# A change to a kernel

A Trainium2 kernel in raw Bass. Each change is traced through the code before it is run; then its result is given, and at the end why.

## The inputs

From the reference program:

~~~python
D_MODEL = 1024
BATCH = 1
SEQ = 512
DEPTH = 2
CHUNK = 64
N_MIXERS = 2
N_LAYERS_A = (DEPTH + 1) // 2
N_LAYERS_B = DEPTH // 2
EPS = 1e-6
DN_HEADS = 8
DN_DK = 128
DN_DV = 128
DN_CONV = 4
DN_QK = DN_HEADS * DN_DK
DN_V = DN_HEADS * DN_DV
DN_CONV_DIM = 2 * DN_QK + DN_V
DN_IN = DN_CONV_DIM + DN_V + 2 * DN_HEADS
SW_HEADS = 16
SW_KV_HEADS = 4
SW_HEAD_DIM = 64
SW_GROUPS = SW_HEADS // SW_KV_HEADS
SW_WINDOW = 128
SW_WINDOW_CHUNKS = SW_WINDOW // CHUNK
SW_IN = (SW_HEADS + 2 * SW_KV_HEADS) * SW_HEAD_DIM
ROPE_THETA = 10000.0
D_FF = 4 * D_MODEL
PLE_DIM = 256
kernel_name = "hybrid_deltanet_swa_sink_encoder"
_drawn_inputs = setup_inputs
def setup_inputs(seed: int = 0) -> dict:
    key = jax.random.key(seed)
    ks = jax.random.split(key, 24)
    f32 = jnp.float32
    nrm = lambda k, shape, scale: jax.random.normal(k, shape, f32) * scale
    return {
        "x": nrm(ks[0], (BATCH, SEQ, D_MODEL), 1.0),
        "p": nrm(ks[1], (DEPTH, BATCH, SEQ, PLE_DIM), 1.0),
        "positions": jax.random.randint(ks[2], (BATCH, 1), 0, 4096, jnp.int32)
                     + jnp.arange(SEQ, dtype=jnp.int32)[None, :],
        "norm_mix": 1.0 + nrm(ks[3], (DEPTH, D_MODEL), 0.02),
        "norm_mlp": 1.0 + nrm(ks[4], (DEPTH, D_MODEL), 0.02),
        "norm_ple": 1.0 + nrm(ks[5], (DEPTH, D_MODEL), 0.02),
        "norm_final": 1.0 + nrm(ks[6], (D_MODEL,), 0.02),
        "dn_w_in": nrm(ks[7], (N_LAYERS_A, D_MODEL, DN_IN), D_MODEL ** -0.5),
        "dn_conv_w": nrm(ks[8], (N_LAYERS_A, DN_CONV, DN_CONV_DIM), DN_CONV ** -0.5),
        "dn_a_log": jnp.log(jax.random.uniform(ks[9], (N_LAYERS_A, DN_HEADS), f32, 1.0, 16.0)),
        "dn_dt_bias": 1.0 + nrm(ks[10], (N_LAYERS_A, DN_HEADS), 0.1),
        "dn_norm_w": 1.0 + nrm(ks[11], (N_LAYERS_A, DN_DV), 0.02),
        "dn_w_out": nrm(ks[12], (N_LAYERS_A, DN_V, D_MODEL), DN_V ** -0.5),
        "sw_w_in": nrm(ks[13], (N_LAYERS_B, D_MODEL, SW_IN), D_MODEL ** -0.5),
        "sw_b_in": nrm(ks[14], (N_LAYERS_B, SW_IN), 0.02),
        "sw_sinks": nrm(ks[15], (N_LAYERS_B, SW_HEADS), 0.5),
        "sw_w_out": nrm(ks[16], (N_LAYERS_B, SW_HEADS * SW_HEAD_DIM, D_MODEL), (SW_HEADS * SW_HEAD_DIM) ** -0.5),
        "sw_b_out": nrm(ks[17], (N_LAYERS_B, D_MODEL), 0.02),
        "mlp_w_up": nrm(ks[18], (DEPTH, D_MODEL, D_FF), D_MODEL ** -0.5),
        "mlp_w_down": nrm(ks[19], (DEPTH, D_FF, D_MODEL), D_FF ** -0.5),
        "ple_w_proj": nrm(ks[20], (DEPTH, PLE_DIM, D_MODEL), PLE_DIM ** -0.5),
        "ple_w_gate": nrm(ks[21], (DEPTH, D_MODEL, D_MODEL), D_MODEL ** -0.5),
    }
def setup_inputs(seed=0):
    import zlib
    import numpy as np
    out = dict(_drawn_inputs(seed))
    spreads = {}
    factors = {'norm_mix': 3.163,
     'norm_mlp': 2.704,
     'norm_ple': 64.0,
     'norm_final': 7.349,
     'dn_dt_bias': 43.844,
     'dn_norm_w': 5.718,
     'sw_b_in': 13.629,
     'sw_sinks': 64.0,
     'sw_b_out': 39.712,
     'dn_a_log': 5.94}
    for name, (base, spread) in spreads.items():
        noise = np.random.default_rng([zlib.crc32(name.encode()), seed]).standard_normal(out[name].shape)
        drawn = base * np.exp(spread * noise) if base else spread * noise
        out[name] = __import__('jax').numpy.asarray(drawn.astype(out[name].dtype))
    for name, factor in factors.items():
        out[name] = (out[name] * factor).astype(out[name].dtype)
    return out
~~~

## The kernel

This version passes the check below. Parts that the changes do not touch are left out, as marked.

~~~python
import math
from contextlib import ExitStack
import numpy as np
import concourse.bass as bass
from concourse import mybir
F32 = mybir.dt.float32
F32R = mybir.dt.float32r
I32 = mybir.dt.int32
ALU = mybir.AluOpType
ACT = mybir.ActivationFunctionType
AX = mybir.AxisListType.X
P = 128
D = 1024
S = 512
KT = D // P
NT = S // P
CH = 64
# ... lines 18 to 21 left out
EARLY = HEADS_A - 2
HD = 64
KVH = 4
GRP = 4
HALF = HD // 2
# ... lines 27 to 32 left out
SCALE = HD ** -0.5
TWO_PI = (6.28125, 0.0019350051879882812, 3.019916050561733e-07)
def hybrid_trunk(nc, x, p, positions, norm_mix, norm_mlp, norm_ple, norm_final,
# ... lines 36 to 39 left out
    with ctx:
        def sb(name, shape, dt=F32):
            return ctx.enter_context(nc.sbuf_tensor(name, shape, dt))
        def sem(name):
            return ctx.enter_context(nc.semaphore(name))
        hT = sb("hT", [P, KT, S])
        aH, aL = sb("aH", [P, KT, S], F32R), sb("aL", [P, KT, S], F32R)
        bH, bL = sb("bH", [P, KT, S], F32R), sb("bL", [P, KT, S], F32R)
        wRaw = sb("wRaw", [P, 2, PW])
        wH, wL = sb("wH", [P, 2, PW], F32R), sb("wL", [P, 2, PW], F32R)
        psum = ctx.enter_context(nc.psum_tensor("psum", [P, 8, S], F32))
        bank = [psum[:, i, :] for i in range(8)]
        ropeC, ropeS = sb("ropeC", [P, S]), sb("ropeS", [P, S])
        ident = sb("ident", [P, P])
        ones = sb("ones", [P, P])
        rBC = sb("rBC", [P, S])
# ... lines 56 to 58 left out
        sqT = sb("sqT", [P, 2, S])
        sqSum = sb("sqSum", [P, S])
# ... lines 61 to 65 left out
        tile_done = sem("tile_done")
# ... lines 67 to 72 left out
        def load_square(sp, n, view):
            s = n % 2
            dst = wRaw[:, s, :].rearrange("p (k n) -> p k n", k=KT)
            for q in range(2):
                sp.dma_start(dst[:, 4 * q:4 * q + 4, :], view[:, 4 * q:4 * q + 4, :]).then_inc(panel_in[s], PANEL_INC // 2)
# ... lines 78 to 89 left out
        def panel_parts(w, slot, n, split):
# ... lines 91 to 93 left out
            if not (isinstance(n, int) and N_SW <= n <= N_SW + GRP):
                return [v]
            order = "p (k f g c) -> p k f g c" if split else "p (k g f c) -> p k f g c"
            v = v.rearrange(order, k=KT, f=2, g=KVH)
            return [v[:, :, f] for f in range(2)]
        def prep_hi(act, n, slot, extra=0):
# ... lines 100 to 104 left out
            last = [nc.scalar.copy(o, r) for o, r in zip(panel_parts(wH, slot, n, True), panel_parts(wRaw, slot, n, False))][-1]
            last.then_inc(panel_hi, 1)
        def prep_lo(dve, n, slot, half=None):
            if isinstance(n, int) and n >= N_END:
                return
            dve.wait_ge(panel_hi, n + 1)
            last = [nc.vector.tensor_tensor(o, r, h_.bitcast(F32), ALU.subtract)
                    for o, r, h_ in zip(*([v if half is None else v[:, half * v.shape[1] // 2:(half + 1) * v.shape[1] // 2]
                                           for v in panel_parts(w, slot, n, w is not wRaw)] for w in (wL, wRaw, wH)))][-1]
            if half != 0:
                last.then_inc(panel_lo, 1)
# ... lines 116 to 122 left out
        R_BK = R_BQ + 2 * GRP
        colsA, colsB = sb("colsA", [P, R_NORMW + 1]), sb("colsB", [P, R_BK + 2])
        sinks = sb("sinks", [P, KVH, GRP])
        vBias = sb("vBias", [P, KVH * HD])
# ... lines 127 to 130 left out
        work = sbd("work", [P, 10, S])
# ... lines 132 to 161 left out
        def consts_sp(sp):
# ... lines 163 to 176 left out
            for j in range(GRP):
                for f in range(2):
                    src = sw_b_in[0, 0:D].rearrange("(g j f i) -> j f g i", g=KVH, j=GRP, f=2)[j:j + 1, f]
                    sp.dma_start(rowsB[R_BQ + 2 * j + f:R_BQ + 2 * j + f + 1, :].rearrange("o (g i) -> o g i", g=KVH), src).then_inc(late_in, 16)
            for f in range(2):
                src = sw_b_in[0, D:D + KVH * HD].rearrange("(o g f i) -> o f g i", o=1, g=KVH, f=2)[:, f]
                sp.dma_start(rowsB[R_BK + f:R_BK + f + 1, :].rearrange("o (g i) -> o g i", g=KVH), src).then_inc(late_in, 16)
            sp.dma_start(sinks[:].rearrange("p g j -> p (g j)"), sw_sinks[0:1, :].to_broadcast([P, KVH * GRP])).then_inc(late_in, 16)
            sp.dma_start(vBias[:], sw_b_in[0:1, D + KVH * HD:].to_broadcast([P, KVH * HD])).then_inc(late_in, 16)
        N_CONST = 16 * (7 + 1 + 3)
        N_LATE = 16 * (2 + 2 * GRP + 2 + 2)
        posI = sbd("posI", [P, NT], I32)
        posF = sbd("posF", [P, NT])
        freq = sbd("freq", [P, HALF])
        ang = sbd("ang", [P, 2, NT, HALF])
        turn = sbd("turn", [P, 2, NT, HALF])
# ... lines 193 to 197 left out
        rope_ok = sem("rope_ok")
        def rope_dve(dve):
# ... lines 200 to 204 left out
            for s_ in range(2):
                v.tensor_tensor(ang[:, s_], posF[:].unsqueeze(2).to_broadcast([P, NT, HALF]),
                                freq[:].unsqueeze(1).to_broadcast([P, NT, HALF]), ALU.mult)
# ... lines 208 to 214 left out
            v.tensor_scalar(turn[:], turn[:], big, None, ALU.subtract)
            dve.drain()
            for part in TWO_PI:
                v.scalar_tensor_tensor(out=ang[:], in0=turn[:], scalar=-part, in1=ang[:], op0=ALU.mult, op1=ALU.add)
# ... lines 219 to 222 left out
        def rope_act(act):
            act.wait_ge(ang_ok, 1)
            for g in range(KVH):
                last = nc.scalar.activation(trig[:, :, :, g * HALF:(g + 1) * HALF], ang[:], ACT.Sin)
            last.then_inc(trig_ok, 1)
        def rope_act2(act):
            act.wait_ge(trig_done, 1)
            nc.scalar.copy(ropeC[:], bank[6])
            nc.scalar.copy(ropeS[:], bank[7]).then_inc(rope_ok, 1)
# ... lines 232 to 238 left out
        def consts_pool(pool):
# ... lines 240 to 252 left out
            for i in range(HALF):
                g.memset(freq[:, i:i + 1], float(np.float32(THETA) ** (-np.float32(2 * i) / np.float32(HD))))
# ... lines 255 to 265 left out
            keep(v, 0, [[-2, CH], [0, 2]], 1)
            keep(v, 0, [[2, CH], [0, 2]], -1)
            keep(v, -1, [[0, CH], [1, 2]], 0)
# ... lines 269 to 313 left out
        def first_tr_act(act):
            act.wait_ge(cols_done, 1)
            nc.scalar.copy(colsA[:], bank[4][:, 0:R_NORMW + 1]).then_inc(cols_ok, 1)
            act.drain()
            for k in range(KT):
                act.wait_ge(x_tr, KT + k + 1)
                nc.scalar.activation(aH[:, k, :], bank[XB[k % 4]], ACT.Copy, scale=gains[:, 0, k:k + 1]).then_inc(x_hi, 1)
# ... lines 321 to 324 left out
        def first_tr_dve(dve):
            dve.wait_ge(cols_ok, 1)
            for k in range(KT):
                dve.wait_ge(x_hi, k + 1)
                nc.vector.scalar_tensor_tensor(out=aL[:, k, :], in0=bank[XB[k % 4]], scalar=gains[:, 0, k:k + 1],
                                               in1=aH[:, k, :].bitcast(F32), op0=ALU.mult, op1=ALU.subtract).then_inc(x_lo, 1)
# ... lines 331 to 344 left out
        def gates_act(act):
            act.wait_ge(const_in, N_CONST)
            nc.scalar.copy(gwH[:], gw[:]).then_inc(gw_hi, 1)
        def gates_act2(act):
            act.wait_ge(gateT_done, 1)
            nc.scalar.copy(kHatT[0:GATE_COLS, :], bank[4][0:GATE_COLS, :]).then_inc(gateT_ok, 1)
            prep_hi(act, 1, 1)
            act.wait_ge(cols_done, 2)
            nc.scalar.copy(colsB[:], bank[7][:, 0:R_BK + 2]).then_inc(cols_ok, 1)
# ... lines 354 to 364 left out
        def gates_dve(dve):
            v = nc.vector
            dve.wait_ge(gw_hi, 1)
            v.tensor_tensor(gwL[:], gw[:], gwH[:].bitcast(F32), ALU.subtract).then_inc(gw_lo, 1)
# ... lines 369 to 399 left out
        def gates_pe(pe):
            pe.wait_ge(gw_lo, 1)
            pe.wait_ge(x_lo, KT)
            for k in range(KT):
                last = product(bank[4][0:GATE_COLS, :], gwH[:, k, :], gwL[:, k, :], aH[:, k, :], aL[:, k, :], k == 0, k == KT - 1)
            last.then_inc(gateT_done, 1)
        def gates_pe2(pe):
            pe.wait_ge(rope_ok, 1)
# ... lines 408 to 427 left out
        inv, decM = t4(xScaled[:, 1, 0:S]), t4(xScaled[:, 1, S:])
        invT, tMask = t4(xScaled[:, 2, 0:S]), t4(xScaled[:, 2, S:])
        solT = [t4(xScaled[:, 3, i * S:(i + 1) * S]) for i in range(2)]
        taps = sbd("taps", [P, CONV, S])
        kDec = [trig[:, i] for i in range(2)]
        vSc = sbd("vSc", [P, 2, NT, P])
        kHatT = sbd("kHatT", [P, S])
# ... lines 435 to 437 left out
        yF = sbd("yF", [P, S])
# ... lines 439 to 446 left out
        NL = len(LEVELS)
# ... lines 448 to 498 left out
        def load_dn(sp, h, j):
            for i in range(2):
                dst = wRaw[:, j, i * D:(i + 1) * D].rearrange("p (k n) -> p k n", k=KT)
                sp.dma_start(dst, dn_in_v[:, :, bass.ds(h * P + (2 * j + i) * D, P)]).then_inc(panel_in[j], PANEL_INC // 2)
# ... lines 503 to 507 left out
        def dn_out_sp(sp):
            for m in range(4):
                n = N_DNOUT + m
                sp.wait_ge(panel_lo, n - 1)
                dst = wRaw[:, n % 2, 0:EARLY * 256].rearrange("p (k n) -> p k n", k=EARLY)
                v = dn_w_out[0][0:EARLY * P, 256 * m:256 * m + 256].rearrange("(k p) n -> p k n", p=P)
                for q in range(2):
                    ks = slice(q * EARLY // 2, (q + 1) * EARLY // 2)
                    sp.dma_start(dst[:, ks, :], v[:, ks, :]).then_inc(panel_in[n % 2], PANEL_INC // 2)
# ... lines 517 to 525 left out
        def project_pe(pe, h, u0, u1, first=False):
            for u in range(u0, u1):
# ... lines 528 to 536 left out
                last = product(bank[b % 2], wH[:, b // 2, c:c + P], wL[:, b // 2, c:c + P],
                               aH[:, k, :], aL[:, k, :], k == 0, k == KT - 1)
                if k == KT - 1:
                    last.then_inc(tile_done, 1)
        def out_early_pe(pe, u0, u1):
            for u in range(u0, u1):
                m, k = u // EARLY, u % EARLY
                n = N_DNOUT + m // 2
                if k == 0:
# ... lines 546 to 549 left out
                    elif m == 1:
# ... lines 551 to 562 left out
        def taps_act(act, h, b, first=False):
# ... lines 564 to 566 left out
            for c in range(CONV):
                last = nc.scalar.activation(taps[:, c, c:S], bank[b % 2][:, 0:S - c], ACT.Copy,
# ... lines 569 to 582 left out
        def silu_dve(dve, h, b, s, reused):
            dve.wait_ge(tanh_ok, 4 * h + (1, 2, 4)[b])
            if reused:
                if b == 0:
                    dve.wait_ge(ws_done, 3 * h - 3)
                elif b == 2:
# ... lines 589 to 612 left out
        def dn_step_pe(pe, b, a, p, s, out0=None):
            done = [0 if out0 is None else out0]
            def fill(n):
# ... lines 616 to 618 left out
                elif out0 is not None:
# ... lines 620 to 759 left out
        def dn_step_act(act, b, a, p, s, n):
# ... lines 761 to 766 left out
            def tail(part):
                if b is None:
                    return
                if part == 0:
                    act.wait_ge(o_ok, 4 * b + 4)
                    c_.activation(oSq, oTok[:], ACT.Square).then_inc(osq_ok, 1)
                else:
                    act.wait_ge(y_ok, b + 1)
                    c_.copy(bH[:, b, :], yF[:]).then_inc(yh_ok, 1)
            def inverse(i):
                act.wait_ge(xtr_done, (NL + 1) * a + i + 1)
                dst = inv if i == 0 else solT[1 - s] if i == NL else invT
                c_.copy(dst, t4(bank[BZ])).then_inc(xtr_ok, 1)
# ... lines 780 to 814 left out
        def dn_step_dve(dve, b, a, p, s, n, reused):
            v = nc.vector
            tt, stt = v.tensor_tensor, v.scalar_tensor_tensor
# ... lines 818 to 829 left out
            def advance(n):
# ... lines 831 to 842 left out
                else:
                    dve.wait_ge(oq_ok, 3 * b + n)
                    tt(oTok[:, n, :], oTok[:, n, :], bank[BO][:, P:2 * P], ALU.add).then_inc(o_ok, 1)
            def tail(part):
                if b is None:
                    return
                if part == 0:
                    tt(os4[:, 1, :], rq[:, s, :], rq[:, s, :], ALU.mult)
# ... lines 851 to 853 left out
                    tt(os4[:, 0, :], os4[:, 0, :], os4[:, 1, :], ALU.mult)
                    dve.drain()
                    v.tensor_scalar(os4[:, 0, :], os4[:, 0, :], 1.0 / (P * P), EPS, ALU.mult, ALU.add).then_inc(os_ok, 1)
                elif part == 1:
# ... lines 858 to 861 left out
                    tt(oTok[:], oTok[:], bc(os4[:, 3, :]), ALU.mult).then_inc(on_ok, 1)
                elif part == 2:
                    dve.wait_ge(otr_done, b + 1)
                    stt(out=yF[:], in0=bank[BS], scalar=normW, in1=zF[s], op0=ALU.mult, op1=ALU.mult).then_inc(y_ok, 1)
                else:
                    dve.wait_ge(yh_ok, b + 1)
                    tt(bL[:, b, :], yF[:], bH[:, b, :].bitcast(F32), ALU.subtract).then_inc(yl_ok, 1)
            def masked(i):
                dve.wait_ge(t_done, NL * a + i + 1)
                tt(tMask, t4(bank[BY]), bm(maskLev[:, i, :]), ALU.mult).then_inc(t_ok, 1)
            def grown(i):
                dve.wait_ge(p_done, NL * a + i + 1)
                tt(inv, inv, t4(bank[BX]), ALU.subtract).then_inc(x_ok, 1)
            if a is None:
# ... lines 876 to 884 left out
                prep_lo(dve, n, n % 2)
# ... lines 886 to 898 left out
            tt(cK[:, a_, :], kc[:, 0, :], hc[:, a_, B_, :], ALU.mult).then_inc(c_ok, 1)
# ... lines 900 to 902 left out
            prep_lo(dve, n, 1, 0)
            dve.wait_ge(decC_ok, a + 1)
            dve.wait_ge(kk_done, a + 1)
            tt(lowT, t4(bank[BZ]), decC, ALU.mult)
            residual(1)
            dve.drain()
            tt(invT, lowT, bm(maskPair[:]), ALU.mult)
            solved(1)
            dve.drain()
            tt(invT, bm(ident[:]), invT, ALU.subtract).then_inc(x1_ok, 1)
            advance(1)
            dve.wait_ge(ktr_done, a + 1)
            tt(kDec[a_], t4(bank[BY]), bc(hc[:, a_, ED_, :]), ALU.mult).then_inc(kd_ok, 1)
            residual(2)
            prep_lo(dve, n, 1, 1)
# ... lines 918 to 922 left out
            tt(attT[a_], t4(bank[BX]), decM, ALU.mult).then_inc(att_ok, 1)
# ... lines 924 to 934 left out
            for i in range(1, NL):
                masked(i)
                if p is not None:
                    if i == 1:
                        silu_dve(dve, p, 0, s, reused)
                    elif i == 4:
                        silu_dve(dve, p, 1, s, reused)
                elif i in (2, 4):
# ... lines 943 to 946 left out
                if i == VTR:
                    dve.wait_ge(vtr_done, a + 1)
                    dve.wait_ge(vs_ok, a + 1)
                    tt(vSc[:, a_], t4(bank[BZ]), bc(kc[:, 1, :]), ALU.mult).then_inc(vs_tok, 1)
# ... lines 951 to 954 left out
                if i in (2, 3):
                    prep_lo(dve, n + 1, 0, i - 2)
            tail(3)
            if p is None:
                out_early_dve(dve, 4)
                prep_lo(dve, n + 2, 1)
# ... lines 961 to 1008 left out
        def dn_dve(dve):
            for b in range(2):
                silu_dve(dve, 0, b, 0, False)
            prep_lo(dve, 2, 0)
# ... lines 1013 to 1035 left out
        acc = sb("acc", [P, KT, S])
        pleT = sb("pleT", [P, KT, S])
# ... lines 1038 to 1042 left out
        pH, pL = sbm("pH", [P, 2, S], F32R), sbm("pL", [P, 2, S], F32R)
        hid = sbm("hid", [P, 2, S])
        hid2 = sbm("hid2", [P, 2, S])
        rSq = sbm("rSq", [P, S])
        diag = sbm("diag", [P, NT, P])
        gA2, gB2 = sbm("gA2", [P, 2, S]), sbm("gB2", [P, 2, S])
# ... lines 1049 to 1058 left out
        n_ok = sem("n_ok")
# ... lines 1060 to 1070 left out
        X_A, X_B = (aH, aL), (bH, bL)
# ... lines 1072 to 1082 left out
        def next_dve(dve, u, m):
# ... lines 1084 to 1086 left out
            nc.vector.scalar_tensor_tensor(out=NEXT[u][1][:, m, :], in0=hT[:, m, :], scalar=gains[:, u + 1, m:m + 1],
                                           in1=NEXT[u][0][:, m, :].bitcast(F32), op0=ALU.mult, op1=ALU.subtract).then_inc(next_lo, 1)
# ... lines 1089 to 1105 left out
        def norm_dve(dve, u):
            dve.wait_ge(n_sum, u + 1)
            if u == 5:
                nc.vector.tensor_reduce(sums5[:], bank[7][:, 0:3 * NT].rearrange("p (t i) -> p t i", i=3), AX, ALU.add)
                dve.drain()
                nc.vector.tensor_scalar(msq[:, 0:NT], sums5[:], 1.0 / D, EPS, ALU.mult, ALU.add).then_inc(n_ms, 1)
                dve.wait_ge(n_r, u + 1)
                return
            nc.vector.tensor_scalar(msq[:, 0:NT], bank[7][:, 0:NT], 1.0 / D, EPS, ALU.mult, ALU.add).then_inc(n_ms, 1)
            dve.wait_ge(n_r, u + 1)
            nc.vector.tensor_tensor(diag[:], ident[:].unsqueeze(1).to_broadcast([P, NT, P]),
                                    rCol.unsqueeze(2).to_broadcast([P, NT, P]), ALU.mult).then_inc(n_diag, 1)
# ... lines 1118 to 1120 left out
        def norm_act(act, u):
            act.wait_ge(n_bc, u + 1)
            nc.scalar.copy(rBC[:], bank[7]).then_inc(n_ok, 1)
        def panel_tile(slot, k, c):
            return slice(k * 256 + c * P, k * 256 + c * P + P)
        def out_pe(pe, n0, u, X, ready):
            for m in range(KT):
# ... lines 1128 to 1132 left out
                for k in range(KT):
                    if m == 0:
                        ready(pe, k)
# ... lines 1136 to 1143 left out
        def out_dve(dve, n0, u, bias):
            for m in range(KT):
                if m % 2 == 0:
                    prep_lo(dve, n0 + m // 2 + 1, (n0 + m // 2 + 1) % 2)
# ... lines 1148 to 1153 left out
        def dn_last_pe(pe):
            pe.wait_ge(panel_lo, N_DNLAST + 1)
            s = N_DNLAST % 2
            def part(m, k):
# ... lines 1158 to 1161 left out
            for m in range(4):
                part(m, 0)
            pe.wait_ge(yl_ok, EARLY + 2)
            for m in range(4):
                part(m, 1).then_inc(tile_done, 1)
            for m in range(4, KT):
                pe.wait_ge(res_ok, m - 3)
                part(m, 0)
                part(m, 1).then_inc(tile_done, 1)
# ... lines 1171 to 1176 left out
        def dn_last_dve(dve):
            prep_lo(dve, N_MLP0, N_MLP0 % 2)
# ... lines 1179 to 1228 left out
        def up_dve(dve, i, g, n0, Y, extra):
            for m in range(KT):
                if m % 2 == 0:
                    prep_lo(dve, n0 + 8 * g + m // 2 + 1, (n0 + m // 2 + 1) % 2)
# ... lines 1233 to 1236 left out
                nc.vector.tensor_tensor(Y[1][:, m, :], hid2[:, m % 2, :], Y[0][:, m, :].bitcast(F32), ALU.subtract).then_inc(hid_lo, 1)
        def down_dve(dve, i, g, n0, u, last, extra):
            for m in range(KT):
                if m % 2 == 0:
                    prep_lo(dve, n0 + 8 * g + 4 + m // 2 + 1, (n0 + m // 2 + 1) % 2)
# ... lines 1242 to 1277 left out
        def mlp_dve(dve, i, n0, u, X, Y):
            extra = tiles_before(n0) - 2 * n0
            up_dve(dve, i, 0, n0, Y, extra)
            norm_dve(dve, u - 1)
# ... lines 1282 to 1288 left out
            dve.wait_ge(n_ok, norms_bc(u - 1))
# ... lines 1290 to 1292 left out
        def norms_bc(u):
            return u + 1
        def mlp_sp(sp, i, n0):
            up, down = mlp_w_up[i], mlp_w_down[i]
            with sp.Fori(0, GROUPS) as g:
# ... lines 1298 to 1304 left out
                for j in range(4):
                    n = n0 + 8 * g + 4 + j
                    sp.wait_ge(panel_lo, n - 1)
                    for q in range(2):
                        v = down[bass.ds(g * D + q * S, S), 256 * j:256 * j + 256].rearrange("(k p) n -> p k n", p=P)
# ... lines 1310 to 1316 left out
                for t in range(NT):
                    last = nc.tensor.transpose(bank[2 + c][:, rng(t)], pTok[:, t, rng(c)], ident[:])
                last.then_inc(ptr_done, 1)
        def ple_in_act(act, i):
            for c in range(2):
                act.wait_ge(ptr_done, 2 * i + c + 1)
                nc.scalar.copy(pH[:, c, :], bank[2 + c]).then_inc(p_hi, 1)
        def ple_in_dve(dve, i):
            for c in range(2):
                dve.wait_ge(p_hi, 2 * i + c + 1)
                nc.vector.tensor_tensor(pL[:, c, :], bank[2 + c], pH[:, c, :].bitcast(F32), ALU.subtract).then_inc(p_lo, 1)
        def ple_pe(pe, i, n0, u, X):
            pe.wait_ge(panel_lo, n0 + 1)
            pe.wait_ge(p_lo, 2 * i + 2)
            for m in range(KT):
                if m >= 4:
                    pe.wait_ge(ple_ok, 8 * i + m - 3)
                for k in range(2):
                    c = slice(k * D + m * P, k * D + m * P + P)
                    last = product(bank[m % 4], wH[:, n0 % 2, c], wL[:, n0 % 2, c], pH[:, k, :], pL[:, k, :], k == 0, k == 1)
                last.then_inc(tile_done, 1)
            norm_pe_sum(pe, u - 1)
            for m in range(KT):
                n = n0 + 1 + m // 2
                if m % 2 == 0:
                    pe.wait_ge(panel_lo, n + 1)
                if m >= 2:
                    pe.wait_ge(gate_in, 8 * i + m - 1)
                for k in range(KT):
                    if m == 0:
                        pe.wait_ge(next_lo, 8 * u - 8 + k + 1)
                    c = panel_tile(0, k, m % 2)
                    last = product(bank[4 + m % 2], wH[:, n % 2, c], wL[:, n % 2, c], X[0][:, k, :], X[1][:, k, :], k == 0, k == KT - 1)
                last.then_inc(tile_done, 1)
                if m == 0:
                    norm_pe_bc(pe, u - 1)
        def ple_act(act, i, n0, u):
            for m in range(KT):
                if m == 4:
                    prep_hi(act, n0 + 1, (n0 + 1) % 2)
                act.wait_ge(tile_done, tiles_before(n0) + m + 1)
                nc.scalar.copy(pleT[:, m, :], bank[m % 4]).then_inc(ple_ok, 1)
            norm_act(act, u - 1)
            for m in range(KT):
                if m % 2 == 0:
                    prep_hi(act, n0 + 2 + m // 2, (n0 + 2 + m // 2) % 2)
                act.wait_ge(gate_in, 8 * i + m + 1)
                nc.scalar.activation(gB2[:, m % 2, :], gA2[:, m % 2, :], ACT.Tanh, scale=0.5).then_inc(gate_th, 1)
                if m:
                    next_act(act, u, m - 1)
            next_act(act, u, KT - 1)
        def ple_dve(dve, i, n0, u):
            prep_lo(dve, n0 + 1, (n0 + 1) % 2)
            norm_dve(dve, u - 1)
            def finish(m):
                dve.wait_ge(gate_th, 8 * i + m + 1)
                dve.wait_ge(ple_ok, 8 * i + m + 1)
                nc.vector.scalar_tensor_tensor(out=pleT[:, m, :], in0=gB2[:, m % 2, :], scalar=1.0, in1=pleT[:, m, :],
                                               op0=ALU.add, op1=ALU.mult)
                dve.drain()
                nc.vector.scalar_tensor_tensor(out=hT[:, m, :], in0=pleT[:, m, :], scalar=0.5, in1=hT[:, m, :],
                                               op0=ALU.mult, op1=ALU.add).then_inc(res_ok, 1)
            for m in range(KT):
                if m % 2 == 0:
                    prep_lo(dve, n0 + 2 + m // 2, (n0 + 2 + m // 2) % 2)
                dve.wait_ge(tile_done, tiles_before(n0 + 1) + m + 1)
                if m == 0:
                    dve.wait_ge(n_ok, norms_bc(u - 1))
                nc.vector.tensor_tensor(gA2[:, m % 2, :], bank[4 + m % 2], rBC[:], ALU.mult).then_inc(gate_in, 1)
                finish(m)
                if m:
                    next_dve(dve, u, m - 1)
            next_dve(dve, u, KT - 1)
        def ple_sp(sp, i, n0):
            v = ple_w_proj[i].rearrange("(k p) n -> p k n", p=P)
            dst = wRaw[:, n0 % 2, :].rearrange("p (k n) -> p k n", k=2)
            sp.wait_ge(panel_lo, n0 - 1)
            for q in range(2):
                sp.dma_start(dst[:, q, :], v[:, q, :]).then_inc(panel_in[n0 % 2], PANEL_INC // 2)
            for j in range(4):
# ... lines 1397 to 1403 stand in the diff
        vT = pleT[:, 0:2, :].rearrange("p a b -> p (a b)").rearrange("p (t c) -> p t c", t=NT)
        vMix = pleT[:, 2:4, :].rearrange("p a b -> p (a b)").rearrange("p (t c) -> p t c", t=NT)
        probs = [acc[:, i, :].rearrange("p (e k) -> p e k", e=GRP) for i in range(2)]
        probsT = [acc[:, 4 + i, :] for i in range(2)]
        t1, t2, rot = pleT[:, 2, :], pleT[:, 3, :], [pleT[:, 4 + i, :] for i in range(4)]
        mxs = sqSum[:, 0:12 * GRP].rearrange("p (s a j) -> p s a j", s=2, a=6)
        qk_t = sem("qk_t")
# ... lines 1411 to 1420 stand in the diff
        mx_ok = sem("mx_ok")
        ex_ok = sem("ex_ok")
        pr_ok = sem("pr_ok")
        ptr2_done = sem("ptr2_done")
        pt_ok = [sem("pt_ok0"), sem("pt_ok1")]
        vm_ok = sem("vm_ok")
        pv_done = sem("pv_done")
        o_hi = sem("o_hi")
        o_lo = sem("o_lo")
        ATB = NT * KVH
        def load_rotary(sp, j):
            n = N_SW + 1 + j
            v = sw_w_in[0][:, 0:D].rearrange("(k p) (g j c) -> p j g k c", p=P, g=KVH, j=GRP)
            dst = wRaw[:, n % 2, :].rearrange("p (k g c) -> p k g c", k=KT, g=KVH)
            for g in range(KVH):
                sp.dma_start(dst[:, :, g], v[:, j, g]).then_inc(panel_in[n % 2], PANEL_INC // KVH)
        def load_mixer_out(sp, j):
            n = N_SWOUT + j
            dst = wRaw[:, n % 2, :].rearrange("p (a j n) -> p a j n", a=2, j=GRP)
            src = sw_w_out[0][:, 256 * j:256 * j + 256].rearrange("(a r j d) n -> a r d j n", a=2, r=2, j=GRP)
# ... lines 1441 to 1460 stand in the diff
                if 1 <= j <= GRP:
# ... lines 1462 to 1475 stand in the diff
        def att_pe(pe, u, X):
            n0 = N_SW
            for j in range(GRP + 1):
                n = n0 + j
                pe.wait_ge(panel_lo, n + 1)
                for f in range(2):
                    if j:
                        pe.wait_ge(qk_t, 2 * j - 1 + f)
                    for k in range(KT):
                        if j == 0 and f == 0:
                            pe.wait_ge(next_lo, 8 * u - 8 + k + 1)
                        wv = [w[:, n % 2, panel_tile(0, k, f)] for w in (wH, wL)]
                        last = product(bank[f], wv[0], wv[1], X[0][:, k, :], X[1][:, k, :], k == 0, k == KT - 1)
                    last.then_inc(tile_done, 1)
                    if j == 0 and f == 0:
                        norm_pe_sum(pe, u - 1)
                if j == 0:
                    norm_pe_bc(pe, u - 1)
            n = n0 + GRP + 1
            pe.wait_ge(panel_lo, n + 1)
            for t in range(NT):
                for k in range(KT):
                    w = [w_[:, n % 2, k * 256:(k + 1) * 256] for w_ in (wH, wL)]
                    o = bank[2 + t // 2][:, (t % 2) * 256:(t % 2) * 256 + 256]
                    nc.tensor.matmul(o, X[0][:, k, rng(t)], w[0], start=(k == 0), stop=False)
                    nc.tensor.matmul(o, X[1][:, k, rng(t)], w[0], start=False, stop=False)
# ... lines 1502 to 1514 stand in the diff
                rows = slice((g // 2) * HD, (g // 2 + 1) * HD)
# ... lines 1516 to 1528 stand in the diff
                if g % 2 == 0 and i >= 4:
                    pe.wait_ge(o_lo, i // 2 - 1)
                o = bank[6 + i // 2 % 2][(g % 2) * HD:(g % 2 + 1) * HD]
                d = slice(g * HD, (g + 1) * HD)
                if t:
                    pe.wait_ge(vm_ok, t)
                    nc.tensor.matmul(o[:, 0:2 * P], vMix[:, t, d], probsT[i % 2][:, 0:2 * P], start=True, stop=True)
# ... lines 1536 to 1547 stand in the diff
                for e in range(GRP):
                    nk = P if t or e >= 2 else CH
                    last = nc.tensor.transpose(bank[4 + i % 2][0:nk, rng(e)], probs[i % 2][:, e, 0:nk], ident[:])
                last.then_inc(ptr2_done, 1)
                if i:
                    values(i - 1)
# ... lines 1554 to 1570 stand in the diff
                act.wait_ge(mx_ok, i + 1)
                if i >= 2:
                    act.wait_ge(ptr2_done, i - 1)
                for e in range(GRP):
                    nk = P if t or e >= 2 else CH
                    last = a_.activation(probs[i % 2][:, e, 0:nk], bank[i % 4][:, e * P:e * P + nk], ACT.Exp, bias=mx[:, 3, e:e + 1],
                                         scale=SCALE, accum_out=mx[:, 4, e:e + 1])
                last.then_inc(sc_read, 1)
                a_.activation(mx[:, 5, :], mx[:, 2, :], ACT.Exp).then_inc(ex_ok, 1)
            def keep(i):
                act.wait_ge(ptr2_done, i + 1)
                if i < KVH:
                    a_.copy(probsT[i % 2][0:CH, 0:2 * P], bank[4 + i % 2][0:CH, 0:2 * P])
                    a_.copy(probsT[i % 2][:, 2 * P:], bank[4 + i % 2][:, 2 * P:]).then_inc(pt_ok[0], 1)
                else:
                    a_.copy(probsT[i % 2], bank[4 + i % 2]).then_inc(pt_ok[0], 1)
            def out_hi(i):
                t, g = i // KVH, i % KVH
                if g % 2:
                    act.wait_ge(pv_done, i + 1)
                    a = g // 2
                    a_.copy(O[0][:, GRP * a:GRP * a + GRP, rng(t)].rearrange("p j (c q) -> p j c q", c=2),
                            bank[6 + i // 2 % 2].rearrange("p (c j q) -> p j c q", c=2, j=GRP)).then_inc(o_hi, 1)
            exps(0)
            for i in range(ATB):
                if i + 1 < ATB:
                    exps(i + 1)
                if i % 2 == 0:
                    keep(i)
                if i >= 2:
                    out_hi(i - 2)
                if i == KVH:
                    prep_hi(act, N_SWOUT, N_SWOUT % 2)
            for i in range(ATB - 2, ATB):
                out_hi(i)
        def att_dve(dve, u, O):
# ... lines 1607 to 1624 stand in the diff
                    dve.wait_ge(qk_lo, 2 * j)
                st(out=rot[0], in0=t1, scalar=b1, in1=ropeC[:], op0=ALU.add, op1=ALU.mult)
                st(out=rot[1], in0=t2, scalar=b2, in1=ropeS[:], op0=ALU.add, op1=ALU.mult)
                st(out=rot[2], in0=t2, scalar=b2, in1=ropeC[:], op0=ALU.add, op1=ALU.mult)
                st(out=rot[3], in0=t1, scalar=b1, in1=ropeS[:], op0=ALU.add, op1=ALU.mult)
                dve.drain()
                tt(rot[0], rot[0], rot[1], ALU.subtract).then_inc(qk_r, 1)
# ... lines 1632 to 1640 stand in the diff
                    v.tensor_copy(sinks2[rows, :, c, :], sinks[rows].rearrange("p g (b r) -> p g b r", r=2)[:, :, :, a])
            for t in range(NT):
                dve.wait_ge(tile_done, tiles_before(n0 + GRP + 1) + t // 2 + 1)
                st(out=vT[:, t, :], in0=bank[2 + t // 2][:, (t % 2) * 256:(t % 2) * 256 + 256], scalar=rCol[:, t:t + 1],
                   in1=vBias[:], op0=ALU.mult, op1=ALU.add).then_inc(v_ok, 1)
            def maxima(i):
                t, g, mx = i // KVH, i % KVH, mxs[:, i % 2]
                dve.wait_ge(sc_done, i + 1)
                src = bank[i % 4].rearrange("p (e k) -> p e k", e=GRP)
                if t:
                    v.tensor_reduce(mx[:, 0, :], src, AX, ALU.max)
                else:
                    v.tensor_reduce(mx[:, 0, 0:2], src[:, 0:2, 0:CH], AX, ALU.max)
                    v.tensor_reduce(mx[:, 0, 2:4], src[:, 2:4], AX, ALU.max)
                dve.drain()
                st(out=mx[:, 1, :], in0=mx[:, 0, :], scalar=SCALE, in1=sinks2[:, g].rearrange("p c b -> p (c b)"), op0=ALU.mult, op1=ALU.max)
                dve.drain()
                tt(mx[:, 2, :], sinks2[:, g].rearrange("p c b -> p (c b)"), mx[:, 1, :], ALU.subtract)
                v.tensor_scalar(mx[:, 3, :], mx[:, 1, :], -1.0, None, ALU.mult).then_inc(mx_ok, 1)
            def out_lo(i):
                t, g = i // KVH, i % KVH
                if g % 2:
                    a = g // 2
                    dve.wait_ge(o_hi, i // 2 + 1)
                    hi, lo = (o[:, GRP * a:GRP * a + GRP, rng(t)].rearrange("p j (c q) -> p j c q", c=2) for o in O)
                    tt(lo, bank[6 + i // 2 % 2].rearrange("p (c j q) -> p j c q", c=2, j=GRP), hi.bitcast(F32), ALU.subtract).then_inc(o_lo, 1)
            maxima(0)
            maxima(1)
            for i in range(ATB):
                mx = mxs[:, i % 2]
                dve.wait_ge(ex_ok, i + 1)
                tt(mx[:, 0, :], mx[:, 4, :], mx[:, 5, :], ALU.add)
                dve.drain()
                v.reciprocal(mx[:, 1, :], mx[:, 0, :])
                dve.drain()
                if i < KVH:
                    tt(probs[i % 2][:, 0:2, 0:CH], probs[i % 2][:, 0:2, 0:CH], mx[:, 1, 0:2].unsqueeze(2).to_broadcast([P, 2, CH]), ALU.mult)
                    tt(probs[i % 2][:, 2:4], probs[i % 2][:, 2:4], mx[:, 1, 2:4].unsqueeze(2).to_broadcast([P, 2, P]), ALU.mult).then_inc(pr_ok, 1)
                else:
                    tt(probs[i % 2], probs[i % 2], mx[:, 1, :].unsqueeze(2).to_broadcast([P, GRP, P]), ALU.mult).then_inc(pr_ok, 1)
                if i + 2 < ATB:
                    dve.drain()
                    maxima(i + 2)
                if i % 2:
                    dve.wait_ge(ptr2_done, i + 1)
                    if i < KVH:
                        v.tensor_copy(probsT[1][0:CH, 0:2 * P], bank[5][0:CH, 0:2 * P])
                        v.tensor_copy(probsT[1][:, 2 * P:], bank[5][:, 2 * P:]).then_inc(pt_ok[1], 1)
                    else:
                        v.tensor_copy(probsT[1], bank[5]).then_inc(pt_ok[1], 1)
                if i >= 2:
                    out_lo(i - 2)
                if i == KVH:
                    prep_lo(dve, N_SWOUT, N_SWOUT % 2)
            for i in range(ATB - 2, ATB):
                out_lo(i)
        def att_pool(pool):
            for t in range(1, NT):
                pool.wait_ge(v_ok, t + 1)
                nc.gpsimd.tensor_copy(vMix[0:CH, t, :], vT[0:CH, t, :])
                nc.gpsimd.tensor_copy(vMix[CH:P, t, :], vT[CH:P, t - 1, :]).then_inc(vm_ok, 1)
        out_v = out[0]
        ftr_done = sem("ftr_done")
        fout_ok = [sem("fout_ok0"), sem("fout_ok1")]
        def final_pe(pe):
            def part(src, i):
                for t in range(NT):
                    last = nc.tensor.matmul(bank[7][:, 3 * t + i:3 * t + i + 1], src[:, rng(t)], ones[:, 0:1], start=True, stop=True)
                return last
            def turn_back(i):
                t, hf = i // 2, i % 2
                if i >= 6:
                    pe.wait_ge(fout_ok[i % 2], 1)
                for k in range(4):
                    last = nc.tensor.transpose(bank[i % 6][:, rng(k)], acc[:, 4 * hf + k, rng(t)], ident[:])
                last.then_inc(ftr_done, 1)
            pe.wait_ge(sq_used, 8 * 5 + 6)
            part(sqSum, 0)
            pe.wait_ge(sq_done, 8 * 5 + 7)
            part(sqT[:, 0, :], 1)
            pe.wait_ge(sq_done, 8 * 5 + 8)
            part(sqT[:, 1, :], 2).then_inc(n_sum, 1)
# ... lines 1723 to 1734 left out
        def final_sp(sp):
            for i in range(2 * NT):
                t, hf = i // 2, i % 2
                sp.wait_ge(fout_ok[hf], t + 1)
                sp.dma_start(out_v[t * P:(t + 1) * P, hf * S:(hf + 1) * S], pleT[:, i, :]).then_inc(out_done, 16)
# ... lines 1740 to 1787 left out
        def _(dve):
# ... lines 1789 to 1794 left out
            prep_lo(dve, 0, 0)
            gates_dve2(dve)
            prep_lo(dve, 1, 1)
# ... lines 1798 to 1805 left out
            norm_dve(dve, 5)
# ... lines 1807 to 1824 left out
def kernel(**inputs):
# ... lines 1826 to 1835 left out
    args.append(nc.dram_tensor("out_0", (1, S, D), F32, kind="ExternalOutput").ap())
# ... lines 1837 to 1839 left out
~~~

## The check

Each version is built for the chip and then run in the instruction-level simulator with its race detector on. The run must end, and the outputs must be finite and agree with the reference within bounds. A version can fail by a data race, a semaphore race, a deadlock, NaN or inf, wrong values, a read of memory that it has not written, or a refusal by the build. The simulator fills memory that was never written with NaN and refuses most reads of bytes that still belong to an earlier tile.

## Change 1, to the kernel above

~~~diff
--- before.py
+++ after.py
@@ -1397,7 +1397,16 @@
                 sp.wait_ge(panel_lo, n0 + j)
                 load_square(sp, n0 + 1 + j, square_panel(ple_w_gate[i], 0, 256 * j))
         mlp_mem.close()
-        qkHi, qkLo = [[a[:, 2 * i:2 * i + 2, :] for i in range(4)] for a in (aH, aL)]
+        def stack_parts(a):
+            rows = [a[:, 2 * i:2 * i + 2, :].rearrange("p a b -> p (a b)") for i in range(4)]
+            return [[rows[0][:, f * S:(f + 1) * S] for f in range(2)], rows[1:3], [rows[3], rows[0]]]
+        qkHi, qkLo = stack_parts(aH), stack_parts(aL)
+        def placed(parts, j, f):
+            if j == 0:
+                return parts[0][f].rearrange("p (o m c) -> p m o c", o=2, c=CH)
+            return parts[1 + (j - 1) // 2][f].rearrange("p (n r c) -> p n r c", r=2, c=CH)[:, :, (j - 1) % 2]
+        def by_chunk(rows, j):
+            return rows.rearrange("p (m o c) -> p m o c", o=2, c=CH) if j == 0 else rows.rearrange("p (n c) -> p n c", c=CH)
         qS = sb("qS", [P, 2, 2, 2, S // CH, 2, CH], F32R)
         kS = sb("kS", [P, 4 * S + 2 * P], F32R)
         sinks2 = sb("sinks2", [P, KVH, 2, 2])
@@ -1411,10 +1420,9 @@
         qk_r = sem("qk_r")
         qk_hi = sem("qk_hi")
         qk_lo = sem("qk_lo")
-        hi_moved = [sem("hi_moved0"), sem("hi_moved1")]
-        lo_moved = [sem("lo_moved0"), sem("lo_moved1")]
-        k_hi_moved = [sem("k_hi_moved0"), sem("k_hi_moved1")]
-        k_lo_moved = [sem("k_lo_moved0"), sem("k_lo_moved1")]
+        hi_moved = [sem("k_hi_moved"), sem("qa_hi_moved"), sem("qb_hi_moved")]
+        lo_moved = [sem("k_lo_moved"), sem("qa_lo_moved"), sem("qb_lo_moved")]
+        MOVED = 16 * 2 * KVH
         v_ok = sem("v_ok")
         sc_done = sem("sc_done")
         sc_read = sem("sc_read")
@@ -1441,20 +1449,18 @@
             for a in range(2):
                 for r in range(2):
                     sp.dma_start(dst[r * HD:(r + 1) * HD, a], src[a, r]).then_inc(panel_in[n % 2], PANEL_INC // 4)
-        def stack(queue, j, f, i):
-            ready, part, moved = ((qk_hi, qkHi, hi_moved if j else k_hi_moved), (qk_lo, qkLo, lo_moved if j else k_lo_moved))[i]
-            queue.wait_ge(ready, 2 * j + f + 1)
-            for g in range(KVH):
-                src = part[j % 4][g * HALF:(g + 1) * HALF, f, :].bitcast(F32)
-                r = (g // 2) * HD + f * HALF
-                if j:
-                    dst = qS[r:r + HALF, (j - 1) // 2, g % 2, i, :, (j - 1) % 2, :]
-                    queue.dma_start(dst.bitcast(F32), src.rearrange("p (n c) -> p n c", c=CH)).then_inc(moved[f], 16)
-                    continue
-                c0 = (2 * (g % 2) + i) * S
-                for odd in range(2):
-                    dst = kS[r:r + HALF, c0 + odd * S // 2:c0 + (odd + 1) * S // 2].rearrange("p (m c) -> p m c", c=CH)
-                    queue.dma_start(dst.bitcast(F32), src.rearrange("p (m o c) -> p m o c", o=2, c=CH)[:, :, odd]).then_inc(moved[f], 16)
+        def stack(queue, w, i):
+            ready, part, moved = ((qk_hi, qkHi, hi_moved), (qk_lo, qkLo, lo_moved))[i]
+            for f in range(2):
+                queue.wait_ge(ready, 4 * w + f + 1)
+                for g in range(KVH):
+                    src = part[w][f][g * HALF:(g + 1) * HALF].bitcast(F32)
+                    r = (g // 2) * HD + f * HALF
+                    if w:
+                        dst = qS[r:r + HALF, w - 1, g % 2, i].rearrange("p n r c -> p (n r c)")
+                    else:
+                        dst = kS[r:r + HALF, (2 * (g % 2) + i) * S:(2 * (g % 2) + i + 1) * S]
+                    queue.dma_start(dst.bitcast(F32), src).then_inc(moved[w], 16)
         def att_sp(sp):
             for j in range(GRP + 2):
                 sp.wait_ge(panel_lo, N_SW + j - 1)
@@ -1462,14 +1468,10 @@
                     load_rotary(sp, j - 1)
                 else:
                     load_square(sp, N_SW + j, square_panel(sw_w_in[0], 0, D + (256 if j else 0)))
-                if j in (2, 3):
-                    stack(sp, 0, j - 2, 0)
-                elif j >= 4:
-                    for f in range(2):
-                        stack(sp, j - 3, f, 0)
-            for j in range(3, GRP + 1):
-                for f in range(2):
-                    stack(sp, j, f, 0)
+                if j == GRP:
+                    stack(sp, 0, 0)
+            stack(sp, 1, 0)
+            stack(sp, 2, 0)
             for j in range(4):
                 sp.wait_ge(panel_lo, N_SWOUT + j - 1)
                 load_mixer_out(sp, j)
@@ -1502,13 +1504,7 @@
                     last = nc.tensor.matmul(o, X[0][:, k, rng(t)], w[1], start=False, stop=(k == KT - 1))
                 if t % 2:
                     last.then_inc(tile_done, 1)
-            for f in range(2):
-                pe.wait_ge(k_hi_moved[f], 16 * KVH * 2)
-                pe.wait_ge(k_lo_moved[f], 16 * KVH * 2)
-                pe.wait_ge(hi_moved[f], 16 * KVH * GRP)
-                pe.wait_ge(lo_moved[f], 16 * KVH * GRP)
-            pe.wait_ge(v_ok, NT)
-            def scores(i):
+            def scores(i, heads=range(2)):
                 t, g = i // KVH, i % KVH
                 if i >= 4:
                     pe.wait_ge(sc_read, i - 3)
@@ -1516,13 +1512,14 @@
                 for c in range(2):
                     apart = S // 2 if c else S // 2 - CH
                     nk = 2 if c or t else 1
-                    for jp in range(2):
+                    for jp in heads:
                         o = bank[i % 4][:, (2 * c + jp) * P:(2 * c + jp) * P + nk * CH].rearrange("p (a k) -> p a k", a=nk)
                         q = [qS[rows, jp, g % 2, part, 2 * t + c].rearrange("p r c -> p (r c)") for part in range(2)]
                         k = [kS[rows, (2 * (g % 2) + part) * S + t * CH:(2 * (g % 2) + part) * S + t * CH + 2 * apart]
                              .rearrange("p (a k) -> p a k", a=2)[:, 0:nk, 0:CH] for part in range(2)]
                         last = product(o, q[0], q[1], k[0], k[1], True, True)
-                last.then_inc(sc_done, 1)
+                if 1 in heads:
+                    last.then_inc(sc_done, 1)
             def values(i):
                 t, g = i // KVH, i % KVH
                 pe.wait_ge(pt_ok[i % 2], i // 2 + 1)
@@ -1536,12 +1533,21 @@
                 else:
                     nc.tensor.matmul(o[:, 0:2 * P], vT[0:CH, 0, d], probsT[i % 2][0:CH, 0:2 * P], start=True, stop=True)
                 nc.tensor.matmul(o[:, 2 * P:4 * P], vT[:, t, d], probsT[i % 2][:, 2 * P:4 * P], start=True, stop=True).then_inc(pv_done, 1)
-            scores(0)
-            scores(1)
+            for w in range(2):
+                pe.wait_ge(hi_moved[w], MOVED)
+                pe.wait_ge(lo_moved[w], MOVED)
+            for i in range(4):
+                if i == 2:
+                    pe.wait_ge(v_ok, NT)
+                scores(i, [0])
+            pe.wait_ge(hi_moved[2], MOVED)
+            pe.wait_ge(lo_moved[2], MOVED)
+            scores(0, [1])
+            scores(1, [1])
             for i in range(ATB):
                 t = i // KVH
                 if i + 2 < ATB:
-                    scores(i + 2)
+                    scores(i + 2, [1] if i < 2 else range(2))
                 pe.wait_ge(pr_ok, i + 1)
                 if i >= 2:
                     pe.wait_ge(pt_ok[i % 2], i // 2)
@@ -1554,17 +1560,22 @@
             values(ATB - 1)
         def att_act(act, u, O):
             n0 = N_SW
+            def upper(j):
+                for f in range(2):
+                    act.wait_ge(qk_r, 2 * j + f + 1)
+                    if j == 3 and f:
+                        act.wait_ge(hi_moved[0], MOVED)
+                    nc.scalar.copy(placed(qkHi, j, f), by_chunk(rot[2 * f], j)).then_inc(qk_hi, 1)
             for j in range(GRP + 1):
                 prep_hi(act, n0 + j + 1, (n0 + j + 1) % 2)
                 if j == 0:
                     norm_act(act, u - 1)
-                for f in range(2):
-                    act.wait_ge(qk_r, 2 * j + f + 1)
-                    if j >= 4:
-                        act.wait_ge(k_hi_moved[f], 16 * KVH * 2)
-                    nc.scalar.copy(qkHi[j % 4][:, f, :], rot[2 * f]).then_inc(qk_hi, 1)
-                for f in range(2):
-                    stack(act, j, f, 1)
+                if j in (2, 4):
+                    stack(act, j // 2 - 1, 1)
+                if j:
+                    upper(j - 1)
+            upper(GRP)
+            stack(act, 2, 1)
             a_ = nc.scalar
             def exps(i):
                 t, mx = i // KVH, mxs[:, i % 2]
@@ -1607,18 +1618,18 @@
             v = nc.vector
             n0 = N_SW
             tt, st = v.tensor_tensor, v.scalar_tensor_tensor
+            prep_lo(dve, n0 + 1, (n0 + 1) % 2)
+            norm_dve(dve, u - 1)
+            dve.wait_ge(n_ok, norms_bc(u - 1))
+            dve.wait_ge(rope_ok, 1)
             for j in range(GRP + 1):
-                prep_lo(dve, n0 + j + 1, (n0 + j + 1) % 2)
-                if j == 0:
-                    norm_dve(dve, u - 1)
                 dve.drain()
-                if j == 0:
-                    dve.wait_ge(n_ok, norms_bc(u - 1))
-                    dve.wait_ge(rope_ok, 1)
                 r0 = R_BQ + 2 * (j - 1) if j else R_BK
                 for f, tf in enumerate((t1, t2)):
                     dve.wait_ge(tile_done, tiles_before(n0 + j) + f + 1)
                     tt(tf, bank[f], rBC[:], ALU.mult).then_inc(qk_t, 1)
+                if j < GRP:
+                    prep_lo(dve, n0 + j + 2, (n0 + j + 2) % 2)
                 dve.drain()
                 b1, b2 = colsB[:, r0:r0 + 1], colsB[:, r0 + 1:r0 + 2]
                 if j:
@@ -1632,9 +1643,9 @@
                 tt(rot[2], rot[2], rot[3], ALU.add).then_inc(qk_r, 1)
                 for f in range(2):
                     dve.wait_ge(qk_hi, 2 * j + f + 1)
-                    if j >= 4:
-                        dve.wait_ge(k_lo_moved[f], 16 * KVH * 2)
-                    tt(qkLo[j % 4][:, f, :], rot[2 * f], qkHi[j % 4][:, f, :].bitcast(F32), ALU.subtract).then_inc(qk_lo, 1)
+                    if j == 3 and f:
+                        dve.wait_ge(lo_moved[0], MOVED)
+                    tt(placed(qkLo, j, f), by_chunk(rot[2 * f], j), placed(qkHi, j, f).bitcast(F32), ALU.subtract).then_inc(qk_lo, 1)
             for a in range(2):
                 rows = slice(a * CH, (a + 1) * CH)
                 for c in range(2):
~~~

### Trace

1. The diff in order.
 - Views: `qkHi, qkLo` become packed rows over aH/aL, with writers addressed by `placed` and `by_chunk`.
 - Semaphores: `hi_moved`, `lo_moved` become three each (k, qa, qb), and `MOVED = 16*2*KVH` = 128.
 - `stack(queue, w, i)` moves a whole row set per DMA, on SP for hi and ACT for lo.
 - `att_sp`: stacks at j == 4, then w = 1, 2 after the loop.
 - `att_pe`: the waits are split; `scores` takes `heads`, and the first four half-scores are issued early.
 - `att_act`: `upper(j-1)` lags one panel, with stacks between.
 - `att_dve`: `prep_lo` moves one panel ahead, and norm and rope waits leave the loop.

2. Views. rows[i] is aH[:, 2i:2i+2, :] flattened, 1024 columns. parts[0][f] = rows[0][:, f*512:(f+1)*512]; parts[1] = [rows[1], rows[2]]; parts[2] = [rows[3], rows[0]]. `placed` for j=0 splits 512 columns as (o=2, m=4, c=64) permuted to m o c. `by_chunk(rot, 0)` is (m o c). Both have shape [P,4,2,64], so column o*256+m*64+c holds source chunk 2m+o. The old kS target `c0 + odd*S//2 + m*64` received chunk 2m+odd, the same layout. For j=1..4 the index is 1+(j-1)//2 = 1,1,2,2, and the 1024 columns split (n=8, r=2, c=64), taken at r=(j-1)%2, giving [P,8,64]. `by_chunk` gives [P,8,64]. The qS row at `[r, w-1, g%2, i]` is [n=8, 2, 64] flat in n, r, c, with jp = w-1 = (j-1)//2 and r = (j-1)%2, as the old code had. Layout matches.

3. DMA legality. The source spans 32 partitions at g*32, the destination 32 at r = (g//2)*64+f*32. The k span is 512 columns, the q span 1024. f32r is bitcast to F32 on both sides, so there is no cast. Each w counts 2 f × 4 g × 16 = 128 = MOVED for both hi and lo. Contiguous runs only, so the descriptor count is small.

4. Ready count in `stack`: `4*w + f + 1`. qk_hi is incremented per (j, f) in order as 2j+f+1. For w=0 and f: 1 and 2, which is j=0, f. For w=1, f: 5, 6, which is j=2, f; this implies j=1 (counts 3, 4) finished too, both halves r of that f. For w=2, f: 9, 10, which is j=4, f. The rows used are [f], written by j=3 f and j=4 f. ACT completes its own copies in FIFO order and each increments on completion, so the thresholds cover both writers.

5. Overwrites in aH/aL. rows[0] holds k (f=0 in the first half, f=1 in the second) and is overwritten first by j=3, f=1, with r=0 columns across all of rows[0]. The guard `if j == 3 and f: act.wait_ge(hi_moved[0], MOVED)` precedes it; j=4 f=1 comes later on the same engine. On DVE `if j == 3 and f: dve.wait_ge(lo_moved[0], MOVED)` does the same for aL. The lo subtraction reads `placed(qkHi, j, f)` after the hi copy. The k hi region is also read by DVE's lo at j=0: DVE lo j=0 must precede ACT's upper(3) f=1. Upper(3) waits qk_r 8, which DVE raises after its j=0 lo, with drains between. Ordered.

6. Is aH/aL free when written at all? X is read by the projection in att_pe. Which X feeds sw? `out_pe` and `X` at the call are left out; qkHi sat in aH in the passing kernel at all columns (part j%4 covers rows 0..3) and was written as early as j=0, while X[0] is read through the V panel. So X must be bH/bL, and the footprint is unchanged. Att outputs O also: out_hi writes O[0]. If O were aH, then stacked source reads would matter: PE waited on every move before values in both versions, and out_hi needs pv_done after that. O = aH would be covered by the hi_moved[2] wait that precedes scores(0,[1]).

7. rot reuse. ACT reads rot[2f] in upper(j); DVE next writes rot[0] at j+1 after `qk_hi` 2j+f+1 was waited for both f. This wait remains. rot[2] is likewise covered. t1/t2 (pleT 2, 3) are DVE-only. Does DVE's loop `if j: dve.wait_ge(qk_lo, 2 * j)` need its own lo increments only; it does.

8. PSUM bank[0], bank[1] in the early part: tile_done of j, PE waits qk_t 2j-1+f before rewriting bank f. Early `scores(i,[0])` write bank 0..3. Banks 0, 1 last held the j=4 projection, read by DVE's qk_t 9, 10. PE now begins after hi_moved[0], hi_moved[1], lo_moved[0], lo_moved[1]. Does that imply DVE read j=4's banks? hi_moved[1] needs qk_hi 6, lo_moved[1] qk_lo 6, only j=2. ACT issues stack lo w=1 at its own j==4 iteration, after `prep_hi(n0+5)`, which is before upper(3). DVE at qk_lo 6 has finished j=2 only; reading banks 0, 1 for j=4 occurs at DVE's j=4. The question is whether anything else on PE orders it.
 PE's V projection: before it, PE waits `panel_lo, n+1` with n = N_SW+5. The new DVE order puts prep_lo(n0+j+2) for j=3 → n0+5 in DVE's j=3 iteration, right after `tt` for j=3 (qk_t 7, 8) and before j=4's tt. So panel_lo N_SW+6 gives no order over j=4's bank reads. The previous order called prep_lo(n0+5) at the head of j=4, also before, but the removed waits `hi_moved` 16*KVH*4 closed it then.
 Remaining on PE before scores(0,[0]): the V panel writes banks 2, 3, no wait seen on qk_t. The v_ok wait comes only at i == 2. So scores(0,[0]) writes bank[0] at columns 0..127 (c=0) and 2P.. (c=1), while DVE's j=4 `tt(tf, bank[f], rBC)` may be reading it. Nothing printed closes it for banks 0 and 1. `last.then_inc(sc_done)` is irrelevant.

9. Does any data path reach j=4 indirectly? DVE j=4 tt needs tile_done 10 of the group, raised by PE's j=4, f=1 before V. DVE must first finish j=3: its lo at f=1 waits `lo_moved[0]` and `qk_hi` 8, which needs ACT upper(3), which comes after ACT's stack(1,1). PE needs qk_t 8 for its j=4. The two chains, DMA completion of w=1 and DVE's rotary j=3 then j=4, run unordered from qk_lo 6. DVE at j=3 has to do tt, tt, prep_lo of a panel, six more ops and waits; PE does 16 k-steps plus the V projection of 4 tiles meanwhile. In timing DVE will often be first, but the unseen lines 1502-1514 in the diff are those shown, with no qk_t wait. Lines before the V panel's `for t` are fully printed in att_pe: only `pe.wait_ge(panel_lo, n + 1)`.

10. Correction check on the V panel wait: panel_lo n+1 = N_SW+6 means prep_lo for panels through N_SW+5. In new order, panel N_SW+5 is prepared in j=3. Banks 0, 1 reads of j=4 follow on DVE, and j=4's tile_done itself is what they wait for, PE's preceding group. Confirmed unordered in program terms, unless the semaphores of step 8 are met late.

11. Remaining places. v_ok NT before i=2 protects banks 2, 3, and v_ok follows all of DVE's j=4 and sinks work, so only i=0, 1 are exposed. Deadlock: ACT's j=4 stack(1,1) waits qk_lo 6, raised by DVE after upper(2), which ACT issued at j=3; satisfied. ACT prep_hi(n0+2) at j=1 precedes upper(0); DVE j=0 prep_lo(n0+2) waits panel_hi n0+3, which needs ACT's j=1 prep_hi, before upper(0): no cycle. At j=3 DVE prep_lo(n0+5) needs ACT's j=4 prep_hi(n0+5), before stack; fine. SP at j=4 waits panel_lo N_SW+3, then stack w=0: satisfied. wH slot reuse rests on left-out prep_hi lines.

12. Forecast: layout, counts and the aH/aL reuse close. The exposed access is PE's write of banks 0 and 1 in scores(0,[0]) and scores(1,[0]) against DVE's j=4 reads, where the removed full-count waits carried the order. The race detector should report an unordered PSUM access; a deadlock or wrong layout looks unlikely.

Verdict before the run: it fails with a data race (chance of passing: 14 in 100).

### Result

The version failed with a data race.

~~~text
PsumBankConflict: PSUM bank conflict (core 0): PE WRITE(psum) and the earlier DVE READ(psum) both use PSUM bank 0, partitions 0-31, and nothing orders them: the earlier instruction is DVE instruction #763 and engine PE is only synchronized with DVE instructions through #754.
Prior Instruction I-3927 : DVE TensorTensor wait:S[tile_done]>=137 out=[dt.float32@pleT_set+1024:[[4096, 128], [1, 512]]] in=[dt.float32@psum_set:[[4096, 128], [1, 512]], dt.float32@rBC_set:[[512, 128], [1, 512]]] op=AluOpType.mult  update:S[qk_t]++1
Current Instruction I-8236 :  PE Matmult wait:S[qa_lo_moved]>=128 out=[dt.float32@psum_set:[[4096, 128], [1, 64]]] in=[dt.float32r@kS_set:[[2304, 64], [1, 64]], dt.float32r@qS_set:[[8192, 64], [1, 128]]] start_tensor_calc=True stop_tensor_calc=False tile_size=(64, 128) tile_position=(0, 0) 
~~~

## Trying a fix

Step 8 found it: DVE #763 is j=4's `tt` into `t1`, nine instructions after #754, the j=3 `prep_lo` seen through `panel_lo`; I-8236 opens `scores(0, [0])` on bank 0. PE must wait for `qk_t` 10, which covers both banks.

~~~diff
--- before.py
+++ after.py
@@ -1534,4 +1534,5 @@
                     nc.tensor.matmul(o[:, 0:2 * P], vT[0:CH, 0, d], probsT[i % 2][0:CH, 0:2 * P], start=True, stop=True)
                 nc.tensor.matmul(o[:, 2 * P:4 * P], vT[:, t, d], probsT[i % 2][:, 2 * P:4 * P], start=True, stop=True).then_inc(pv_done, 1)
+            pe.wait_ge(qk_t, 2 * GRP + 2)
             for w in range(2):
                 pe.wait_ge(hi_moved[w], MOVED)
~~~

`qk_t` rises once for each `tt` that reads bank 0 or 1, ten in all, so the wait orders both last reads before the early scores. Banks 2 and 3 stay behind `v_ok`. The producers need only PE's j=4 tiles, issued earlier, so no cycle arises. The early scores keep their place before the `hi_moved[2]` wait. The remaining risk is a second race hidden behind the first, perhaps in the stacked rows or panel slots. Chance of passing: 88 in 100.

The patched version passed the check.

The pass confirms that `qk_t` at 10 orders both j = 4 reads before the early scores, in the simulator; the patched version was not run on a chip. It cures the fault. Beyond the needed order it gives up only the overlap of `scores(0, [0])` with the read of bank 1: bank 0 alone needs 9, so by the code waits of 9 before `scores(0, [0])` and 10 before `scores(1, [0])` would also do; that was not run. The try's "need only PE's j=4 tiles" is too short: the j = 4 `tt` reads also stand behind DVE's j = 3 waits, on `panel_hi`, `qk_hi` 8 and `lo_moved[0]` among others, but none of these needs the early scores.

## Why change 1 failed

The rule is the check's: a PE write and a DVE read of one bank and quadrant need an order. The passing kernel had it from `hi_moved[f]` and `lo_moved[f]` at 256 and `v_ok` at NT. The Trainium skill's PSUM page agrees: the hardware neither arbitrates nor stalls, and raises `PSUM_COLLISION`. A run on the chip could get wrong data when the two overlap; the version was not run there.

The trace in hindsight. The forecast was right, and step 8 decided it.

False in step 8: "columns 0..127 (c=0)". At t = 0, c = 0, nk is 1, so jp = 0 writes 64 columns, 0..63.

False in step 9: "tile_done 10 of the group" for the j = 4 `tt`. Bank 0's read waits for the 9th; the 10th serves bank 1.

False in step 9: "six more ops". Four `st`, two `tt` and two lo subtractions make eight before j = 4.

False in step 7: "t1/t2 (pleT 2, 3) are DVE-only". The same bytes are `vMix`, which Pool writes and PE reads. Pool first waits for `v_ok` at 2 or more, which DVE raises after its rotary work, so the two uses are ordered.

Step 6 rested on a left-out call for X and O. The failing run settles step 10's "unless": nothing orders the pair. The patched version's pass bears out the layout and deadlock readings of steps 2 and 11 in the simulator.

To carry over. When work that reuses PSUM banks is moved ahead of a broad wait, check that the narrower waits left in front of it still imply the last access by another engine to each bank and quadrant it touches, since a wait on moved operands may cover only earlier loop trips.
